# A change to a kernel

A Trainium2 kernel in raw Bass. Each change is traced through the code before it is run; then its result is given, and at the end why.

## The inputs

From the reference program:

~~~python
D_MODEL = 1024
BATCH = 1
SEQ = 256
DEPTH = 2
CTX_LEN = 256
GRID_W = 64
N_MOD = 9
D_FF = 2816
NORM_EPS = 1e-6
RWKV_HEAD = 64
D_RWKV = 3 * D_MODEL // 4
RWKV_HEADS = D_RWKV // RWKV_HEAD
DECAY_RANK = 64
ICLR_RANK = 64
GATE_RANK = 128
DECAY_SCALE = 0.606531
GN_EPS = 64e-5
D_FOURIER = D_MODEL // 4
FOURIER_GROUPS = 4
FOURIER_GROUP = D_FOURIER // FOURIER_GROUPS
D_A_IN = 3 * D_RWKV + DECAY_RANK + ICLR_RANK + GATE_RANK
D_EVEN_IN = D_A_IN + D_FOURIER
D_MIX_EVEN = D_RWKV + D_FOURIER
D_CONV = 3 * D_MODEL // 4
CONV_WIDTH = 31
POOL_WIDTHS = (2, 4, 8, 16)
D_POOL = D_MODEL // 4
POOL_GROUP = D_POOL // len(POOL_WIDTHS)
D_ODD_IN = 2 * D_CONV + D_POOL
D_MIX_ODD = D_CONV + D_POOL
DN_ALPHA = (2.0 * DEPTH) ** 0.25
DN_BETA = (8.0 * DEPTH) ** -0.25
LN_EPS = 1e-5
RG_WIDTH = D_MODEL
RG_BLOCKS = 16
RG_BLOCK = RG_WIDTH // RG_BLOCKS
CONV_W = 4
RG_C = 8.0
GLA_HEADS = 4
GLA_DK = (D_MODEL // 2) // GLA_HEADS
GLA_DV = D_MODEL // GLA_HEADS
GLA_RANK = 16
MLA_V = 128
def setup_inputs(seed=0):
    out = dict(first_inputs(seed))
    for name, value in second_inputs(seed + 1).items():
        if name != "x":
            out[name + "_2"] = value
    return out
def setup_inputs(seed=0):
    import zlib
    import numpy as np
    out = dict(_drawn_inputs(seed))
    spreads = {}
    factors = {'ctx': 3.627,
     'c_ctx': 5.616,
     'e_k_k': 6.907,
     'e_gn_w': 6.038,
     'e_gn_b': 8.0,
     'o_conv_b': 8.0,
     'o_cnorm_g': 4.989,
     'o_pool_scale': 3.985,
     'mod_b_2': 4.684,
     'conv_b_2': 8.0,
     'rg_ba_2': 31.733,
     'rg_bx_2': 8.0,
     'gla_wa2_2': 3.402,
     'gla_ba_2': 8.0,
     'gla_norm_g_2': 8.0,
     'q_norm_g_2': 8.0,
     'kv_norm_g_2': 8.0}
    for name, (base, spread) in spreads.items():
        noise = np.random.default_rng([zlib.crc32(name.encode()), seed]).standard_normal(out[name].shape)
        drawn = base * np.exp(spread * noise) if base else spread * noise
        out[name] = __import__('jax').numpy.asarray(drawn.astype(out[name].dtype))
    for name, factor in factors.items():
        out[name] = (out[name] * factor).astype(out[name].dtype)
    return out
~~~

## The kernel

This version passes the check below. Parts that the changes do not touch are left out, as marked.

~~~python
from contextlib import ExitStack
import numpy as np
import concourse.bass as bass
from concourse import mybir
ALU = mybir.AluOpType
ACT = mybir.ActivationFunctionType
AX = mybir.AxisListType
F32 = mybir.dt.float32
I32 = mybir.dt.int32
P = 128
D = 1024
DT = D // P
S = 256
# ... lines 14 to 18 left out
PRE = 4
PRE_COLS = 512
PRE_TILES = PRE * PRE_COLS // P
GROUP = 4
SLOT = FT * 2 * P
HD = 64
RT = 6
# ... lines 26 to 43 left out
def constant_table():
    parts, at, n = [], {}, 0
    def add(name, a):
        nonlocal n
        full = np.zeros((P, a.shape[1]), np.float32)
        full[:a.shape[0]] = a
        parts.append(full)
        at[name] = (n, a.shape[1])
        n += a.shape[1]
    add("ident", np.eye(P))
    add("ones", np.ones((P, P)))
# ... lines 55 to 61 stand in the diff
    for w in (2, 4, 8, 16):
        m = np.zeros((S, S))
# ... lines 64 to 69 left out
    up = [i[:, None] < i[None, :], i[:, None] > i[None, :]]
    eye = np.eye(HD, dtype=bool)
# ... lines 72 to 78 left out
    reset = np.ones((P, S))
# ... lines 80 to 86 left out
    f = (np.float32(10000.0) ** (-np.arange(h, dtype=np.float32) / np.float32(h))).astype(np.float32)
    add("freq", np.concatenate([f, f])[:, None])
# ... lines 89 to 98 stand in the diff
    def __init__(self, names):
        self.names = names
        self.first = [0]
        for of in names:
# ... lines 103 to 107 left out
        self.eng, self.sem, self.n = eng, sem, 0
# ... lines 109 to 115 left out
def build(nc, t, out, table_at, stop=None):
    stop = STOP if stop is None else stop
    with ExitStack() as ctx:
        def sb(name, shape, dt=F32):
            return ctx.enter_context(nc.sbuf_tensor(name, shape, dt))
        def sem(name):
            return ctx.enter_context(nc.semaphore(name))
# ... lines 123 to 125 left out
        X = sb("X", [P, 2, DT, S])
        Y = sb("Y", [P, DT, 2 * S])
        ARENA = sb("ARENA", [P, AR])
        W = [sb(f"W{i}", [P, SLOT]) for i in range(2)]
        ADAW = sb("ADAW", [P, 2, GROUP, D])
        CB = sb("CB", [P, 2, D])
        JUNK = sb("JUNK", [P, D])
        SIL = sb("SIL", [P, 2, 2 * S])
# ... lines 134 to 138 left out
        PSF = ctx.enter_context(nc.psum_tensor("PS", [P, 8 * 512], F32))
        PS = [PSF[:, 512 * i:512 * (i + 1)] for i in range(8)]
# ... lines 141 to 150 left out
        PIECES = 4
        def tab(name):
            a, n = table_at[name]
            return CT[:, a:a + n]
        def vec(name, i, n=1):
            a = VEC_AT[name] + i
            return VEC[:, a:a + n]
        ident, ones = tab("ident"), tab("ones")
        eps = {e: tab("eps")[:, k:k + 1] for k, e in enumerate(("rms", "gn", "ln", "rms2", "one", "zero", "halfpi"))}
# ... lines 160 to 167 left out
        s_acc = sem("modulation_group_done")
        s_junk = sem("products_thrown_away")
        s_w = [sem(f"weights_loaded{i}") for i in range(2)]
        s_mm = sem("dense_tile_done")
        s_ev = sem("dense_tile_read")
# ... lines 173 to 179 left out
        s_dve = sem("vector_chain")
        s_act = sem("scalar_chain")
        plan = []
        count = {"w": 0, "t": PRE, "silu": 0}
# ... lines 184 to 188 left out
            sec["ends"] = [sec["t0"] + tiles * (j + 1) for j in range(PAIRS)]
# ... lines 190 to 196 left out
        def proj(chunks):
            sec = dict(kind="proj", chunks=chunks, w0=count["w"], t0=count["t"])
            sec["ends"], n = [], sec["t0"]
            for _, tiles in chunks:
                n += len(tiles)
                sec["ends"].append(n)
            sec["t1"] = n
            count["w"] += len(chunks)
            count["t"] = n
            plan.append(sec)
            return sec
# ... lines 208 to 216 left out
        def wide(c, kt, cols=2 * P):
            return wslot(c)[:, 0:kt * cols].rearrange("p (k n) -> p k n", k=kt)
        HP = 2 * HD
        R_ = region(0, [RT, S])
        V_ = region(1536, [RT, S])
        K_ = region(3072, [RT, S])
        WA = region(4608, [S])
        GD = region(4864, [S])
        U_ = region(5120, [2, S])
        KD = [region(5632 + 1536 * d, [RT, S]) for d in range(2)]
        KA = [region(8704 + 1536 * d, [RT, S]) for d in range(2)]
        Q_ = [region(11776 + 1560 * d, [RT, 4, HD + 1]) for d in range(2)]
        ZP = region(14896, [2, S + 2])
# ... lines 230 to 251 stand in the diff
            return t_[:, UNIT * k:UNIT * (k + n)]
# ... lines 253 to 266 left out
        def half(g):
# ... lines 268 to 295 left out
        s_mix = sem("mixer_weights_loaded")
# ... lines 297 to 304 stand in the diff
        s_pf = [sem(f"first_product_done{t}") for t in range(NT)]
        s_vd = [sem(f"scan_vector_read{t}") for t in range(NT)]
        s_vf = [sem(f"first_product_masked{t}") for t in range(NT)]
        s_va = [sem(f"scan_scalar_read{t}") for t in range(NT)]
# ... lines 309 to 315 stand in the diff
                eng.wait_ge(s_pp[t], e_pe.after(n, e_pe.names[n][-1]))
# ... lines 317 to 352 stand in the diff
                c = sec["w0"] + j
                pe.wait_ge(s_w[c % 2], 32 * (c // 2 + 1))
                kt, n_ = src.shape[1], src.shape[2]
                for q in tiles:
                    pe.wait_ge(s_ev, idx - 3)
                    x = rhs(idx - sec["t0"])
                    m_ = min(P, n_ - q * P)
                    for k in range(kt):
                        last = mm(PS[idx % 4][0:m_, 0:S], wide(c, kt, n_)[:, k, q * P:q * P + m_], x(k),
                                  start=(k == 0), stop=(k == kt - 1))
                    last.then_inc(s_mm, 1)
                    idx += 1
        def rwkv_scan_pe(pe, mm, seq):
            lat = seq == 1
# ... lines 367 to 419 left out
            for n in range(n0, n0 + CH):
# ... lines 421 to 481 left out
                for t in range(NT):
# ... lines 483 to 485 left out
                    products(t, 1, True, (KHT, VT1), (BHT, UU1)).then_inc(s_pp[t], 1)
# ... lines 487 to 550 stand in the diff
                    c = n % CH if d == 0 else CH - 1 - n % CH
                    ex, inc = (0, 1) if d == 0 else (1, 0)
                    end = inc + (HD - 1 if d == 0 else 0)
# ... lines 554 to 574 left out
            for n in range(n0, n0 + CH):
# ... lines 576 to 594 left out
                for t in range(NT):
                    act.wait_ge(s_pp[t], e_pe.after(n, "KBT"))
                    A(part(KHT, t), flat(t, 1, 0), ACT.Copy)
                    A(part(BHT, t), flat(t, 1, 1), ACT.Copy, scale=-1.0).then_inc(s_va[t], 1)
# ... lines 599 to 617 left out
                    out(UU1, t, 0).then_inc(s_va[t], 1)
# ... lines 619 to 677 stand in the diff
                return tab(name).rearrange("p (d e) -> p d e", d=2).unsqueeze(1).to_broadcast([P, TQ, 2, HD])
# ... lines 679 to 685 left out
            def first_b(t, n):
                dve.wait_ge(s_pf[t], e_first.after(n, "B0"))
                of = flat(t, 1).rearrange("p (q d e) -> p q d e", q=TQ, d=2)
                V.tensor_tensor(cols4(MD)[:, qs(t)], of, mask("mblk"), ALU.mult).then_inc(s_vf[t], 1)
# ... lines 690 to 695 left out
            n0 = CH * seq
# ... lines 697 to 700 left out
            for n in range(n0, n0 + CH):
# ... lines 702 to 731 left out
                    out(Q1, t, 0).then_inc(s_vd[t], 1)
# ... lines 733 to 738 stand in the diff
                for t in range(NT):
# ... lines 740 to 747 left out
                for t in range(NT):
                    dve.wait_ge(s_pp[t], e_pe.after(n, "ST"))
                    if lat:
                        dve.wait_ge(s_pp[t], e_pe.after(n, "Y"))
# ... lines 752 to 757 left out
                    if lat:
                        for f in range(2):
                            c = n % CH if f == 0 else CH - 1 - n % CH
# ... lines 761 to 766 stand in the diff
            def chunk(n, d):
                c = n % CH if d == 0 else CH - 1 - n % CH
                return slice(c * HD, (c + 1) * HD)
# ... lines 770 to 816 left out
        def rwkv_dve(dve, V, link, ph):
            m = mixers["rwkv"]
            DS = 0.606531
            link(V.tensor_scalar(MU[:, 0], vec("e_mu", 0, 20), -1.0, 1.0, ALU.mult, ALU.add))
            link(V.tensor_scalar(MU[:, 1], vec("e_mu", 0, 20), 0.5, None, ALU.mult))
            link(V.tensor_scalar(OKA[:, :], vec("e_k_a", 0, RT), -1.0, 1.0, ALU.mult, ALU.add))
# ... lines 823 to 825 left out
            V.memset(Q_[0], 0.0).then_inc(s_shift, 1)
            dve.wait_ge(s_shift, 1)
# ... lines 828 to 922 stand in the diff
                idx = sec["t0"] + i
# ... lines 924 to 926 left out
            dve.wait_ge(s_ev, sec["t1"])
# ... lines 928 to 943 left out
        def conv_plan():
            w = t["o_w_in"][0].rearrange("(k p) n -> p k n", p=P)
            def cols(a):
                return w[:, :, a:a + 2 * P]
# ... lines 948 to 955 left out
            def first(sp):
                sp.wait_ge(s_ev, m["pin"]["t0"])
                for g in range(4):
                    sp.dma_start(POOLW[(g % 2) * HD:(g % 2 + 1) * HD, g // 2], t["o_pool_w"][0, g]).then_inc(s_cw, 16)
# ... lines 960 to 1113 left out
            def cols(a, n_=2 * P):
                return w[:, :, a:a + n_]
# ... lines 1116 to 1338 left out
                    ins = V.tensor_tensor_scan(BC[:, h], tab("reset"), LA[:, h], 0.0, ALU.mult, ALU.add)
# ... lines 1340 to 1637 left out
        mixers = {}
        few = [1, 0, 1, 1, 0, 1, 0, 1, 1, 0, 1] + [1] * 4
        F = [ffn(f1[0], d1[0], 2 * S, [2, 1, 1, 2, 1, 1, 2, 1, 1, 1, 1] + [3, 2, 2, 2], 0, 2, 0.5)]
# ... lines 1641 to 1651 left out
        ends = [e for sec in plan for e in sec["ends"]]
        group0 = 0
        for sec in F:
# ... lines 1655 to 1659 left out
        def add(kind, *args):
            phases.append((kind, *args))
# ... lines 1662 to 1664 left out
        def sum_squares(T, scale, e, centred=False):
# ... lines 1666 to 1735 left out
        def _(sp):
# ... lines 1737 to 1743 left out
            def load_gu(sec, j, u):
                c = sec["w0"] + u
                for g in range(2):
                    sp.dma_start(gate_up(c)[:, g], sec["gu"][:, :, bass.ds(j * (2 * P) + g * FF, 2 * P)])\
                      .then_inc(s_w[c % 2], 16)
            def load_down(sec, j, u):
                c = sec["w0"] + PAIRS + u
                for g in range(2):
                    ks = slice(g * PAIRS, (g + 1) * PAIRS)
                    sp.dma_start(wide(c, FT)[:, ks], sec["down"][:, ks, bass.ds(j * (2 * P), 2 * P)])\
                      .then_inc(s_w[c % 2], 16)
            for sec in plan:
                if sec["w0"] > last_chunk:
                    continue
                if sec["kind"] == "ffn":
# ... lines 1759 to 1762 left out
                    with steps(sp, 2, PAIRS - 1, 2) as j:
                        for u in range(2):
                            sp.wait_ge(s_mm, j * per + (base + per * (u - 1)))
# ... lines 1766 to 1771 left out
                else:
                    if "first" in sec:
                        sec["first"](sp)
                    for j, (src, tiles) in enumerate(sec["chunks"]):
# ... lines 1776 to 1778 left out
                        ns = slice(0, n)
                        halves = [(slice(0, kt // 2), ns), (slice(kt // 2, kt), ns)] if kt > 1 else \
# ... lines 1781 to 1786 stand in the diff
                ks = slice(DT // PIECES * i, DT // PIECES * (i + 1))
                sp.wait_ge(s_xr, n_final - PIECES + 1 + i)
                sp.dma_start(out[:, ks.start * S:ks.stop * S], X[:, 0, ks].rearrange("p k n -> p (k n)")).then_inc(s_out, 16)
            sp.wait_ge(s_out, 16 * PIECES)
        @block.gpsimd
        def _(pool):
            for g, (layer, tile) in enumerate(ADA_GROUPS):
# ... lines 1794 to 1805 stand in the diff
                    pool.wait_ge(s_acc, g - 1)
# ... lines 1807 to 1809 left out
        def _(pe):
# ... lines 1811 to 1823 left out
            def ffn(sec, n_y):
                T, w0, t0, per = sec["T"], sec["w0"], sec["t0"], sec["per"]
                def unit(u, dyn):
                    c = w0 + u
                    n_w = 32 * (c // 2 + 1)
                    pe.wait_ge(s_w[c % 2], n_w if dyn is None else dyn * 16 + n_w)
# ... lines 1830 to 1957 left out
        def _(dve):
# ... lines 1959 to 2087 left out
            def center(n_ns, n_x):
# ... lines 2089 to 2091 left out
                for i in range(PIECES):
                    x = X[:, 0, kt * i:kt * (i + 1)]
                    V.tensor_tensor(x, x, RS[:, 0:S].unsqueeze(1).to_broadcast([P, kt, S]),
                                    ALU.subtract).then_inc(s_xr, 1)
# ... lines 2096 to 2120 left out
            for ph in phases:
                kind, args = ph[0], ph[1:]
# ... lines 2123 to 2127 left out
                elif kind == "mix":
                    mixers[args[0]]["dve"](dve, V, link, ph)
                elif kind in ("gates", "rms", "scaled", "modulate", "center", "layer_norm"):
# ... lines 2131 to 2137 stand in the diff
    import concourse.bacc as bacc
    from concourse.bass_utils import run_bass_kernel_spmd
    nc = bacc.Bacc("TRN2", target_bir_lowering=False, num_devices=1)
    table, table_at = constant_table()
    arrays, t = {}, {}
    laid = {name: inputs[name] for name in INPUTS}
# ... lines 2144 to 2149 stand in the diff
    laid["xT"] = both.transpose(3, 0, 2, 1).reshape(P, 2 * DT * S)
    w = [np.asarray(a) for a in (*inputs["ada_w"], *inputs["mod_w_2"])]
# ... lines 2152 to 2164 left out
~~~

## The check

Each version is built for the chip and then run in the instruction-level simulator with its race detector on. The run must end, and the outputs must be finite and agree with the reference within bounds. A version can fail by a data race, a semaphore race, a deadlock, NaN or inf, wrong values, a read of memory that it has not written, or a refusal by the build. The simulator fills memory that was never written with NaN and refuses most reads of bytes that still belong to an earlier tile.

## Change 1, to the kernel above

~~~diff
--- before.py
+++ after.py
@@ -55,7 +55,7 @@
     half = np.kron(np.eye(2), np.ones((HD, HD)))
     add("half", half)
     a = 2 * np.pi * np.outer(np.arange(HD), np.arange(HD)) / HD
-    add("four_c", np.concatenate([np.kron(np.eye(2), np.cos(a)), np.kron(np.eye(2), np.sin(a))], 1) / np.sqrt(S * HD))
+    four_c = np.concatenate([np.kron(np.eye(2), np.cos(a)), np.kron(np.eye(2), np.sin(a))], 1) / np.sqrt(S * HD)
     b = 2 * np.pi * (np.outer(np.arange(S), np.arange(S)) % S) / S
     four_n = np.concatenate([np.cos(b)[:P], np.cos(b)[P:], -np.sin(b)[:P], -np.sin(b)[P:]], 1)
     pool = []
@@ -89,10 +89,13 @@
     q = np.arange(P)
     add("causal", np.concatenate([(np.arange(S)[None] > q[:, None]) * -3.0e38,
                                   (np.arange(S)[None] > q[:, None] + P) * -3.0e38], 1))
-    add("gla_mask", (i[:, None] <= i[None, :]).astype(float))
+    head = (np.arange(RT * P) // HD)[:, None] == np.arange(2 * RT)[None, :]
+    add("heads", head.reshape(RT, P, 2 * RT).transpose(1, 0, 2).reshape(P, RT * 2 * RT))
+    add("spread", head.T)
     add("eps", np.tile(np.array([[1e-6, 64e-5, 1e-5 / ALPHA ** 2, 1e-5, 1.0, 0.0, np.pi / 2]]), (P, 1)))
     at["resident"] = (0, n)
     add("four_n", four_n)
+    add("four_c", four_c)
     add("pool", np.concatenate(pool, 1))
     return np.concatenate(parts, 1).astype(np.float32), at
 class Events:
@@ -230,22 +233,22 @@
         P65 = region(15412, [4, HD + 1])
         SG = SIL[:, 0, :].rearrange("p (a b) -> p a b", a=2)
         TS = SIL[:, 1, 0:S]
-        T1 = W[0][:, 0:1536].rearrange("p (m t) -> p m t", m=RT)
-        T2 = W[1][:, 0:1536].rearrange("p (m t) -> p m t", m=RT)
-        WUP = W[0][:, 1536:3072].rearrange("p (d n) -> p d n", d=2)
+        CN = SIL[0:2 * RT, 1, S:2 * S]
         YF = Y[:, :, :].rearrange("p a b -> p (a b)")
-        GUP, FN = YF[:, 0:768], YF[:, 768:1792]
-        PT1 = YF[:, 1792:3328].rearrange("p (m t) -> p m t", m=RT)
-        PT2 = KA[0]
+        GUP, FN, FC = YF[:, 0:768], YF[:, 768:1792], YF[:, 1792:2048]
+        PT1 = YF[:, 2048:3584].rearrange("p (m t) -> p m t", m=RT)
+        PT2, BON = KA[0], KD[0]
         F1 = KA[1].rearrange("p m t -> p (m t)")[:, 0:1024].rearrange("p (a b c) -> p a b c", a=2, b=2)
         ZO = region(11776, [DT, S])
-        YO = X[:, 1, 0:RT]
+        YO, FO = X[:, 1, 0:RT], X[:, 1, RT:DT]
         MU = sb("MU", [P, 2, 20])
         OKA = sb("OKA", [P, RT])
         WC = sb("WC", [P, 2, RT, 2])
         NT, TQ, CH = 2, RT // 2, 4
         UNIT = RT * 2 * HD
         AWF = ADAW[:, :, :, :].rearrange("p a b c -> p (a b c)")
+        T1 = AWF[:, 0:RT * S].rearrange("p (m t) -> p m t", m=RT)
+        WUP_REST = AWF[:, 2 * GROUP * D - 512:2 * GROUP * D]
         CBF = CB[:, :, :].rearrange("p a b -> p (a b)")
         def unit(i, n=1):
             t_, k = (W[0], i) if i < 7 else (W[1], i - 7) if i < 14 else (AWF, i - 14) if i < 24 else (CBF, i - 24)
@@ -297,8 +300,11 @@
         s_shift = sem("tile_shifted")
         s_tanh = sem("tanh_ready")
         s_scan = sem("decay_scanned")
-        s_kk = sem("keys_scaled")
         s_sq2 = sem("key_squares_ready")
+        s_ka = sem("rates_scaled")
+        s_kd = sem("direction_keys_ready")
+        s_kp = sem("key_norm_product_done")
+        s_cn = sem("head_norms_inverted")
         s_feat = sem("features_ready")
         s_init = sem("scan_buffers_cleared")
         s_pp = [sem(f"scan_product_done{t}") for t in range(NT)]
@@ -309,7 +315,10 @@
         s_ex = [sem(f"exps_ready{t}") for t in range(NT)]
         s_po = [sem(f"scan_pool_done{t}") for t in range(NT)]
         s_post = sem("bonus_terms_ready")
+        s_pm = sem("post_product_done")
+        s_pd = sem("post_product_read")
         s_pa = sem("post_activations_ready")
+        s_zo = sem("mixed_heads_ready")
         def scan_over(eng, seq):
             n = CH * (seq + 1) - 1
             for t in range(NT):
@@ -317,36 +326,60 @@
                 eng.wait_ge(s_vd[t], e_dve.after(n, e_dve.names[n][-1]))
                 eng.wait_ge(s_va[t], e_act.after(n, "UU1"))
                 eng.wait_ge(s_po[t], e_pool.after(n, "ET2I"))
+        FRONT = [([18, 6, 7], [8, 9, 10, 11, 12, 13], [14, 15, 16, 17]),
+                 ([18, 19, 6, 7], [8, 9, 10, 11, 0, 1], [2, 3, 4, 5, 12, 13, 14, 15, 16, 17, 20, 21])]
+        SPREAD_AFTER = [1, 0]
+        def front_at(seq, t0):
+            first, middle, last = FRONT[seq]
+            at, n = {}, t0
+            for f in first:
+                at[f] = n
+                n += 1
+            for i, f in enumerate(middle):
+                at[f], at["up", 2 * i], at["up", 2 * i + 1] = n, n + 1, n + 3
+                n += 5
+            for f in last:
+                at[f] = n
+                n += 1
+            return at, n
         def rwkv_plan():
             w = t["e_w_in"][0].rearrange("(k p) n -> p k n", p=P)
-            def cols(a, n=2 * P):
-                return w[:, :, a:a + n]
-            m = dict(pa=proj([(cols(256 * j), [0, 1]) for j in range(3, 9)] + [(cols(2304, P), [0])]))
-            m["fa"] = count["t"]
-            count["t"] += 27
-            m["pb"] = proj([(cols(256 * j), [0, 1]) for j in range(11)])
-            m["fb"] = count["t"]
-            count["t"] += 27
-            m["post"] = count["t"]
-            count["t"] += 3 * 4 + 2 + 1
+            def front(seq):
+                at, end = front_at(seq, count["t"])
+                first, middle, last = FRONT[seq]
+                tiles = first + middle + last
+                chunks, ends = [], []
+                while tiles:
+                    n_ = 1 if seq == 0 and tiles[0] == 18 else 2
+                    a = tiles[0] * P
+                    chunks.append((w[:, :, a:a + n_ * P], list(range(n_))))
+                    ends.append(at[tiles[n_ - 1]] + 1)
+                    tiles = tiles[n_:]
+                sec = dict(kind="proj", chunks=chunks, w0=count["w"], t0=count["t"], t1=end, ends=ends, at=at)
+                count["w"] += len(chunks)
+                count["t"] = end
+                plan.append(sec)
+                return sec
+            m = dict(pa=front(0))
+            m["pb"] = front(1)
             wo = t["e_w_out"][0].rearrange("(k p) n -> p k n", p=P)
             m["pc"] = proj([(wo[:, :, 256 * j:256 * (j + 1)], [0, 1]) for j in range(4)])
             m["t1"] = count["t"]
-            m["pa"]["then"] = lambda sp: rwkv_ups(sp, m["pa"]["t1"])
+            def ups(sp):
+                sp.wait_ge(s_acc, F[1]["group0"])
+                sp.dma_start(JUNK[:, :], t["e_ups"][:, 0:D]).then_inc(s_mix, 16)
+                sp.dma_start(WUP_REST, t["e_ups"][:, D:2 * RT * P]).then_inc(s_mix, 16)
+            m["pa"]["after"] = {1: ups}
             m["pb"]["first"] = lambda sp: scan_over(sp, 0)
             m["pc"]["first"] = lambda sp: scan_over(sp, 1)
             def then(sp):
-                rwkv_ups(sp, m["pb"]["t1"])
+                sp.wait_ge(s_mm, m["pb"]["t1"])
                 sp.dma_start(GUP, t["e_g_up"][0]).then_inc(s_mix, 16)
                 a, n_ = table_at["four_n"]
-                sp.dma_start(FN, t["table"][:, a:a + n_]).then_inc(s_mix, 16)
+                sp.dma_start(YF[:, 768:2048], t["table"][:, a:a + n_ + table_at["four_c"][1]]).then_inc(s_mix, 16)
             m["pb"]["then"] = then
             m.update(pe=rwkv_pe, act=rwkv_act, dve=rwkv_dve)
             return m
-        def rwkv_ups(sp, t1):
-            sp.wait_ge(s_mm, t1)
-            sp.dma_start(WUP[0:HD], t["e_w_up"][0].rearrange("d r n -> r d n")).then_inc(s_mix, 16)
-            sp.dma_start(WUP[HD:P], t["e_a_up"][0].rearrange("d r n -> r d n")).then_inc(s_mix, 16)
         def proj_pe(pe, mm, sec, rhs):
             idx = sec["t0"]
             for j, (src, tiles) in enumerate(sec["chunks"]):
@@ -487,64 +520,99 @@
                     if lat:
                         pe.wait_ge(s_vd[t], e_dve.after(n, "UU0"))
                         products(t, 0, False, (MST, keys(n, 1)), (VT0, ARK), (UU0, ARB[n % 2])).then_inc(s_pp[t], 1)
+        def spread(mm, banks, done):
+            for g, b in enumerate(banks):
+                for q in range(2):
+                    last = mm(PS[b][:, q * S:(q + 1) * S], tab("spread")[0:2 * RT, (2 * g + q) * P:(2 * g + q + 1) * P], CN,
+                              start=True, stop=True)
+                last.then_inc(done, 1)
         def rwkv_pe(pe, mm, ph):
             m = mixers["rwkv"]
             pe.wait_ge(s_y, ph[2])
             for seq in range(2):
                 sec = m["pa" if seq == 0 else "pb"]
+                at = sec["at"]
+                first, middle, last = FRONT[seq]
+                order = first + middle + last
                 off = S if seq == 0 else 0
-                proj_pe(pe, mm, sec, lambda i: lambda k: Y[:, k, off:off + S])
-                idx = m["fa" if seq == 0 else "fb"]
-                pe.wait_ge(s_tanh, seq + 1)
-                pe.wait_ge(s_mix, 32 if seq == 0 else 96)
-                for d in range(2):
-                    for q in range(RT):
-                        for h in (slice(0, HD), slice(HD, P)):
-                            pe.wait_ge(s_ev, idx - 3)
-                            mm(PS[idx % 4][:, 0:S], WUP[h, d, q * P:(q + 1) * P], WA[h], start=True, stop=True)\
-                                .then_inc(s_mm, 1)
-                            idx += 1
+                def tile(f):
+                    n_ = order.index(f)
+                    j, q = ((n_ + 1) // 2, (n_ + 1) % 2) if seq == 0 and n_ else divmod(n_, 2)
+                    if seq == 0:
+                        j, q = (0, 0) if n_ == 0 else (1 + (n_ - 1) // 2, (n_ - 1) % 2)
+                    c = sec["w0"] + j
+                    pe.wait_ge(s_w[c % 2], 32 * (c // 2 + 1))
+                    pe.wait_ge(s_ev, at[f] - 3)
+                    cols = sec["chunks"][j][0].shape[2]
+                    for k in range(DT):
+                        last_ = mm(PS[at[f] % 4][:, 0:S], wide(c, DT, cols)[:, k, q * P:(q + 1) * P], Y[:, k, off:off + S],
+                                   start=(k == 0), stop=(k == DT - 1))
+                    last_.then_inc(s_mm, 1)
+                def up(i):
+                    w = JUNK[:, i * P:(i + 1) * P] if i < 8 else WUP_REST[:, (i - 8) * P:(i - 7) * P]
+                    for j, h in enumerate((slice(0, HD), slice(HD, P))):
+                        idx = at["up", i] + j
+                        pe.wait_ge(s_ev, idx - 3)
+                        mm(PS[idx % 4][:, 0:S], w[h], WA[h], start=True, stop=True).then_inc(s_mm, 1)
+                for f in first:
+                    tile(f)
+                for i, f in enumerate(middle):
+                    tile(f)
+                    if i == 0:
+                        pe.wait_ge(s_tanh, 1 if seq == 0 else 2)
+                        pe.wait_ge(s_mix, 32)
+                    up(2 * i)
+                    up(2 * i + 1)
                 pe.wait_ge(s_sq2, seq + 1)
-                for g in range(3):
-                    pe.wait_ge(s_ev, idx - 3)
-                    mm(PS[idx % 4][:, :], tab("half"), T1[:, 2 * g:2 * g + 2, :], start=True, stop=True).then_inc(s_mm, 1)
-                    idx += 1
-                pe.wait_ge(s_ev, idx)
+                for q in range(RT):
+                    last_ = mm(PS[4][0:2 * RT, 0:S], tab("heads")[:, 2 * RT * q:2 * RT * (q + 1)], T1[:, q],
+                               start=(q == 0), stop=(q == RT - 1))
+                last_.then_inc(s_kp, 1)
+                for i, f in enumerate(last):
+                    tile(f)
+                    if i == SPREAD_AFTER[seq]:
+                        pe.wait_ge(s_cn, seq + 1)
+                        spread(mm, (5, 6, 7), s_kp)
+                pe.wait_ge(s_ev, sec["t1"])
                 rwkv_scan_pe(pe, mm, seq)
                 scan_over(pe, seq)
-            idx = m["post"]
-            for r in range(3):
-                if r:
-                    pe.wait_ge(s_pa if r == 1 else s_post, 1)
-                for g in range(3):
-                    pe.wait_ge(s_ev, idx - 3)
-                    src = YO if r == 0 else PT1
-                    mm(PS[idx % 4][:, :], tab("half"), src[:, 2 * g:2 * g + 2, :], start=True, stop=True)\
-                        .then_inc(s_mm, 1)
-                    idx += 1
-            pe.wait_ge(s_pa, 2)
             for g in range(3):
-                pe.wait_ge(s_ev, idx - 3)
+                mm(PS[g][:, :], tab("half"), YO[:, 2 * g:2 * g + 2, :], start=True, stop=True).then_inc(s_pm, 1)
+            pe.wait_ge(s_post, 3)
+            for g in range(3):
+                mm(PS[3 + g][:, :], tab("half"), PT1[:, 2 * g:2 * g + 2, :], start=True, stop=True).then_inc(s_pm, 1)
+            pe.wait_ge(s_tanh, 3)
+            pe.wait_ge(s_mix, 64)
+            for g, b in enumerate((6, 7, 0)):
+                if b == 0:
+                    pe.wait_ge(s_pd, 1)
                 for q in range(2):
-                    last = mm(PS[idx % 4][:, q * S:(q + 1) * S], GUP[:, (2 * g + q) * P:(2 * g + q + 1) * P], GD,
+                    last = mm(PS[b][:, q * S:(q + 1) * S], GUP[:, (2 * g + q) * P:(2 * g + q + 1) * P], GD,
                               start=True, stop=True)
-                last.then_inc(s_mm, 1)
-                idx += 1
-            pe.wait_ge(s_ev, idx)
+                last.then_inc(s_pm, 1)
+            pe.wait_ge(s_pa, 1)
+            pe.wait_ge(s_pd, 4)
+            for q in range(RT):
+                last = mm(PS[3][0:2 * RT, 0:S], tab("heads")[:, 2 * RT * q:2 * RT * (q + 1)], PT2[:, q],
+                          start=(q == 0), stop=(q == RT - 1))
+            last.then_inc(s_pm, 1)
             for tt in range(2):
+                pe.wait_ge(s_pd, 2 + tt)
                 for g in range(2):
-                    last = mm(PS[idx % 4][:, g * S:(g + 1) * S], U_[:, g, tt * P:(tt + 1) * P], tab("four_c"),
-                              start=True, stop=True)
-                last.then_inc(s_mm, 1)
-                idx += 1
-            pe.wait_ge(s_ev, idx)
+                    last = mm(PS[1 + tt][:, g * S:(g + 1) * S], U_[:, g, tt * P:(tt + 1) * P], FC, start=True, stop=True)
+                last.then_inc(s_pm, 1)
+            pe.wait_ge(s_pd, 6)
+            pe.wait_ge(s_cn, 3)
+            spread(mm, (4, 5, 3), s_pm)
+            pe.wait_ge(s_pa, 4)
             for g in range(2):
                 for n_, (tt, sc_) in enumerate(((0, 0), (1, 0), (0, 1), (1, 1))):
-                    last = mm(PS[idx % 4][:, g * S:(g + 1) * S], F1[:, tt, g, sc_ * P:(sc_ + 1) * P],
+                    last = mm(PS[1][:, g * S:(g + 1) * S], F1[:, tt, g, sc_ * P:(sc_ + 1) * P],
                               FN[:, (2 * sc_ + tt) * S:(2 * sc_ + tt + 1) * S], start=(n_ == 0), stop=(n_ == 3))
-            last.then_inc(s_mm, 1)
-            pe.wait_ge(s_ev, m["pc"]["t0"])
-            proj_pe(pe, mm, m["pc"], lambda i: lambda k: ZO[:, k])
+            last.then_inc(s_pm, 1)
+            pe.wait_ge(s_zo, 1)
+            pe.wait_ge(s_pa, 5)
+            proj_pe(pe, mm, m["pc"], lambda i: lambda k: ZO[:, k] if k < RT else FO[:, k - RT])
         def rwkv_scan_act(act, A, seq):
             def exps(t, n):
                 for d in range(2):
@@ -619,59 +687,68 @@
         def rwkv_act(act, A, link, ph):
             m = mixers["rwkv"]
             nsh = 0
+            def target(f):
+                return R_[:, f] if f < 6 else K_[:, f - 6] if f < 12 else V_[:, f - 12] if f < 18 else WA if f == 18 else GD
             for seq in range(2):
                 sec = m["pa" if seq == 0 else "pb"]
-                n_tiles = sec["t1"] - sec["t0"]
-                for i in range(n_tiles):
-                    idx = sec["t0"] + i
-                    act.wait_ge(s_mm, idx + 1)
-                    if seq == 1 and i >= 20:
-                        A(U_[:, i - 20], PS[idx % 4][:, 0:S], ACT.Copy).then_inc(s_ev, 1)
-                        continue
+                at = sec["at"]
+                first, middle, last = FRONT[seq]
+                def tile(f):
+                    nonlocal nsh
+                    ps = PS[at[f] % 4][:, 0:S]
+                    act.wait_ge(s_mm, at[f] + 1)
+                    if f >= 20:
+                        A(U_[:, f - 20], ps, ACT.Copy).then_inc(s_ev, 1)
+                        return
                     act.wait_ge(s_shift, max(nsh, 1))
                     nsh += 1
-                    A(ZP[:, nsh % 2, 1:S + 1], PS[idx % 4][:, 0:S], ACT.Copy).then_inc(s_ev, 1)
-                act.wait_ge(s_shift, nsh + 1)
-                A(WA[0:HD], WA[0:HD], ACT.Tanh).then_inc(s_tanh, 1)
-                idx = m["fa" if seq == 0 else "fb"]
-                for d in range(2):
-                    for q in range(RT):
-                        i = 12 * seq + 6 * d + q
-                        act.wait_ge(s_mm, idx + 1)
-                        if i >= 2:
-                            act.wait_ge(s_scan, i - 1)
-                        A(SG[:, i % 2], PS[idx % 4][:, 0:S], ACT.Sigmoid, bias=vec("e_w0", RT * d + q))\
-                            .then_inc(s_ev, 1)
-                        act.wait_ge(s_mm, idx + 2)
-                        A(KA[d][:, q], PS[(idx + 1) % 4][:, 0:S], ACT.Sigmoid, bias=vec("e_a0", RT * d + q))\
-                            .then_inc(s_ev, 1)
-                        idx += 2
-                act.wait_ge(s_kk, seq + 1)
-                A(T1, K_, ACT.Square).then_inc(s_sq2, 1)
-                for g in range(3):
+                    A(ZP[:, nsh % 2, 1:S + 1], ps, ACT.Copy, scale=MU[:, 1, f:f + 1])
+                    A(target(f), ps, ACT.Copy, scale=MU[:, 0, f:f + 1]).then_inc(s_ev, 1)
+                def up(i):
+                    d, q = divmod(i, RT)
+                    idx = at["up", i]
                     act.wait_ge(s_mm, idx + 1)
-                    A(T2[:, 2 * g:2 * g + 2], PS[idx % 4][:, :].rearrange("p (a b) -> p a b", a=2), ACT.Sqrt)\
-                        .then_inc(s_ev, 1)
-                    idx += 1
-                act.wait_ge(s_feat, seq + 1)
+                    if 12 * seq + i >= 2:
+                        act.wait_ge(s_scan, 12 * seq + i - 1)
+                    A(SG[:, i % 2], PS[idx % 4][:, 0:S], ACT.Sigmoid, bias=vec("e_w0", i)).then_inc(s_ev, 1)
+                    act.wait_ge(s_mm, idx + 2)
+                    A(KA[d][:, q], PS[(idx + 1) % 4][:, 0:S], ACT.Sigmoid, bias=vec("e_a0", i)).then_inc(s_ev, 1)
+                for i, f in enumerate(first):
+                    tile(f)
+                    if f == 18:
+                        act.wait_ge(s_shift, nsh + 1)
+                        A(WA[0:HD], WA[0:HD], ACT.Tanh).then_inc(s_tanh, 1)
+                    if f == 19:
+                        act.wait_ge(s_shift, nsh + 1)
+                        A(GD, GD, ACT.Sigmoid).then_inc(s_tanh, 1)
+                for i, f in enumerate(middle):
+                    tile(f)
+                    if f == 11:
+                        n_keys = nsh
+                    up(2 * i)
+                    up(2 * i + 1)
+                act.wait_ge(s_shift, n_keys + 1)
+                for q in range(RT):
+                    ins = A(T1[:, q], K_[:, q], ACT.Square, scale=vec("e_k_k", q))
+                ins.then_inc(s_sq2, 1)
+                for i, f in enumerate(last):
+                    tile(f)
+                    if i == 0:
+                        act.wait_ge(s_kp, 4 * seq + 1)
+                        A(CN, PS[4][0:2 * RT, 0:S], ACT.Sqrt).then_inc(s_kp, 1)
+                act.wait_ge(s_scan, 12 * (seq + 1))
                 rwkv_scan_act(act, A, seq)
                 scan_over(act, seq)
-            act.wait_ge(s_ev, m["post"] + 3)
-            A(PT1, YO, ACT.Square).then_inc(s_pa, 1)
-            idx = m["post"] + 3
-            for g in range(3):
-                act.wait_ge(s_mm, idx + 1)
-                ins = A(PT2[:, 2 * g:2 * g + 2], PS[idx % 4][:, :].rearrange("p (a b) -> p a b", a=2), ACT.Sqrt,
-                        bias=eps["gn"], scale=1.0 / HD)
-                ins.then_inc(s_ev, 1)
-                idx += 1
-            A(GD, GD, ACT.Sigmoid).then_inc(s_pa, 1)
-            idx = m["post"] + 12
+            act.wait_ge(s_pd, 3)
+            A(PT2, YO, ACT.Square).then_inc(s_pa, 1)
+            act.wait_ge(s_pm, 10)
+            A(CN, PS[3][0:2 * RT, 0:S], ACT.Sqrt, bias=eps["gn"][0:2 * RT], scale=1.0 / HD).then_inc(s_pa, 1)
             for tt in range(2):
-                act.wait_ge(s_mm, idx + 1)
-                A(F1[:, tt], PS[idx % 4][:, :].rearrange("p (a b) -> p a b", a=2), ACT.Copy).then_inc(s_ev, 1)
-                idx += 1
-        def rwkv_scan_dve(dve, V, seq):
+                act.wait_ge(s_pm, 11 + tt)
+                A(F1[:, tt], PS[1 + tt][:, :].rearrange("p (a b) -> p a b", a=2), ACT.Copy).then_inc(s_pa, 1)
+            act.wait_ge(s_pm, 16)
+            A(FO, PS[1][:, :].rearrange("p (a b) -> p a b", a=2), ACT.Copy).then_inc(s_pa, 1)
+        def rwkv_scan_dve(dve, V, link, seq):
             lat = seq == 1
             eye = tab("eye64")
             def mask(name):
@@ -733,6 +810,13 @@
                 for t in range(NT):
                     dve.wait_ge(s_pp[t], e_pe.after(n, "TI"))
                     out(TI, t, 0).then_inc(s_vd[t], 1)
+                if lat and n - n0 < 3:
+                    two = slice(2 * (n - n0), 2 * (n - n0) + 2)
+                    link(V.tensor_tensor(PT1[:, two], KD[0][:, two], KD[1][:, two], ALU.add))
+                    link(V.tensor_tensor(PT1[:, two], PT1[:, two], R_[:, two], ALU.mult))
+                    for q in range(two.start, two.stop):
+                        ins = V.tensor_scalar(PT1[:, q], PT1[:, q], vec("e_r_k", q), None, ALU.mult)
+                    ins.then_inc(s_post, 1)
                 if more:
                     for t in range(NT):
                         first_b(t, n + 1)
@@ -761,6 +845,20 @@
                             y = YO[:, qs(t), c * HD:(c + 1) * HD]
                             ins = V.tensor_tensor(y, outs(t, 0)[:, :, f], y, ALU.add)
                         ins.then_inc(s_vd[t], 1)
+        def rwkv_keys_pool(pool, seq):
+            at = mixers["rwkv"]["pa" if seq == 0 else "pb"]["at"]
+            G = nc.gpsimd
+            before = 0 if seq == 0 else sum(f < 20 for of in FRONT[0] for f in of)
+            order = [f for of in FRONT[seq] for f in of if f < 20]
+            for i in range(2 * RT):
+                d, q = divmod(i, RT)
+                pool.wait_ge(s_ev, at["up", i] + 2)
+                pool.wait_ge(s_shift, before + order.index(6 + q) + 2)
+                G.tensor_scalar(KD[d][:, q], KA[d][:, q], vec("e_k_a", q), OKA[:, q:q + 1], ALU.mult, ALU.add)\
+                    .then_inc(s_ka, 1)
+                pool.wait_ge(s_ka, 2 * RT * seq + i + 1)
+                G.tensor_tensor(KD[d][:, q], KD[d][:, q], K_[:, q], ALU.mult).then_inc(s_kd, 1)
+            pool.wait_ge(s_kd, 2 * RT * (seq + 1))
         def rwkv_scan_pool(pool, seq):
             lat = seq == 1
             G = nc.gpsimd
@@ -828,95 +926,83 @@
             nsh = 0
             for seq in range(2):
                 sec = m["pa" if seq == 0 else "pb"]
-                kinds = list(range(6, 19)) if seq == 0 else list(range(20))
-                for i, f in enumerate(kinds):
-                    idx = sec["t0"] + i
+                at = sec["at"]
+                first, middle, last = FRONT[seq]
+                def tile(f):
+                    nonlocal nsh
+                    if f >= 20:
+                        return
                     nsh += 1
                     z = ZP[:, nsh % 2]
                     o = R_[:, f] if f < 6 else K_[:, f - 6] if f < 12 else V_[:, f - 12] if f < 18 else WA if f == 18 \
                         else GD
-                    dve.wait_ge(s_ev, idx + 1)
+                    dve.wait_ge(s_ev, at[f] + 1)
                     link(V.tensor_tensor(TS, z[:, 0:S], z[:, 2:S + 2], ALU.add))
-                    link(V.tensor_scalar(o, z[:, 1:S + 1], MU[:, 0, f:f + 1], None, ALU.mult))
-                    V.scalar_tensor_tensor(o, TS, MU[:, 1, f:f + 1], o, ALU.mult, ALU.add).then_inc(s_shift, 1)
+                    V.tensor_tensor(o, TS, o, ALU.add).then_inc(s_shift, 1)
                     dve.wait_ge(s_shift, nsh + 1)
-                idx = m["fa" if seq == 0 else "fb"]
-                for d in range(2):
-                    for q in range(RT):
-                        i = 12 * seq + 6 * d + q
-                        dve.wait_ge(s_ev, idx + 1)
-                        link(V.tensor_tensor_scan(TS, tab("reset"), SG[:, i % 2], 0.0, ALU.mult, ALU.add))
-                        ts4 = TS.rearrange("p (c e) -> p c e", c=4)
-                        if d == 0:
-                            V.tensor_scalar(Q_[0][:, q, :, 1:HD + 1], ts4, -DS, None, ALU.mult).then_inc(s_scan, 1)
-                        else:
-                            link(V.tensor_scalar(P65[:, :, 1:HD + 1], ts4, -DS, None, ALU.mult))
-                            V.tensor_tensor(Q_[1][:, q], P65[:, :, HD:HD + 1].to_broadcast([P, 4, HD + 1]), P65,
-                                            ALU.subtract).then_inc(s_scan, 1)
-                        dve.wait_ge(s_scan, i + 1)
-                        idx += 2
-                dve.wait_ge(s_ev, idx)
-                for d in range(2):
-                    for q in range(RT):
-                        ins = V.tensor_scalar(KD[d][:, q], KA[d][:, q], vec("e_k_a", q), OKA[:, q:q + 1], ALU.mult,
-                                              ALU.add)
-                    link(ins)
-                    link(V.tensor_tensor(KD[d], KD[d], K_, ALU.mult))
-                for q in range(RT):
-                    ins = V.tensor_scalar(K_[:, q], K_[:, q], vec("e_k_k", q), None, ALU.mult)
-                ins.then_inc(s_kk, 1)
-                idx += 3
-                dve.wait_ge(s_kk, seq + 1)
-                dve.wait_ge(s_ev, idx)
-                link(V.tensor_scalar(T2, T2, 1e-12, None, ALU.max))
-                link(V.reciprocal(T2, T2))
-                link(V.tensor_tensor(K_, K_, T2, ALU.mult))
+                def up(i):
+                    d, q = divmod(i, RT)
+                    dve.wait_ge(s_ev, at["up", i] + 1)
+                    link(V.tensor_tensor_scan(TS, tab("reset"), SG[:, i % 2], 0.0, ALU.mult, ALU.add))
+                    ts4 = TS.rearrange("p (c e) -> p c e", c=4)
+                    if d == 0:
+                        V.tensor_scalar(Q_[0][:, q, :, 1:HD + 1], ts4, -DS, None, ALU.mult).then_inc(s_scan, 1)
+                    else:
+                        link(V.tensor_scalar(P65[:, :, 1:HD + 1], ts4, -DS, None, ALU.mult))
+                        V.tensor_tensor(Q_[1][:, q], P65[:, :, HD:HD + 1].to_broadcast([P, 4, HD + 1]), P65,
+                                        ALU.subtract).then_inc(s_scan, 1)
+                    dve.wait_ge(s_scan, 12 * seq + i + 1)
+                for f in first:
+                    tile(f)
                 if seq == 1:
-                    link(V.memset(YO, 0.0))
-                V.tensor_tensor(KA[0], KA[0], K_, ALU.mult)
-                V.tensor_tensor(KA[1], KA[1], K_, ALU.mult).then_inc(s_feat, 1)
-                dve.wait_ge(s_feat, seq + 1)
-                rwkv_scan_dve(dve, V, seq)
+                    V.memset(YO, 0.0)
+                for i, f in enumerate(middle):
+                    tile(f)
+                    up(2 * i)
+                    up(2 * i + 1)
+                for i, f in enumerate(last):
+                    tile(f)
+                    if i == 0:
+                        dve.wait_ge(s_kp, 4 * seq + 2)
+                        link(V.tensor_scalar(CN, CN, 1e-12, None, ALU.max))
+                        V.reciprocal(CN, CN).then_inc(s_cn, 1)
+                    if i == SPREAD_AFTER[seq] + 1:
+                        dve.wait_ge(s_kd, 12 * (seq + 1))
+                        dve.wait_ge(s_kp, 5 * (seq + 1))
+                        for q in range(RT):
+                            ins = V.scalar_tensor_tensor(K_[:, q], K_[:, q], vec("e_k_k", q),
+                                                         PS[5 + q // 2][:, (q % 2) * S:(q % 2 + 1) * S], ALU.mult, ALU.mult)
+                        link(ins)
+                        V.tensor_tensor(KA[0], KA[0], K_, ALU.mult)
+                        V.tensor_tensor(KA[1], KA[1], K_, ALU.mult).then_inc(s_feat, 1)
+                        dve.wait_ge(s_feat, seq + 1)
+                rwkv_scan_dve(dve, V, link, seq)
                 scan_over(dve, seq)
-            idx = m["post"]
             for g in range(3):
-                dve.wait_ge(s_mm, idx + 1)
+                dve.wait_ge(s_pm, g + 1)
                 yg = YO[:, 2 * g:2 * g + 2]
-                pv = PS[idx % 4][:, :].rearrange("p (a b) -> p a b", a=2)
-                ins = V.scalar_tensor_tensor(yg, pv, -1.0 / HD, yg, ALU.mult, ALU.add)
-                ins.then_inc(s_ev, 1)
-                idx += 1
-            dve.wait_ge(s_ev, idx)
-            dve.wait_ge(s_ev, idx + 3)
-            idx += 3
-            link(V.reciprocal(PT2, PT2))
-            link(V.tensor_tensor(YO, YO, PT2, ALU.mult))
+                pv = PS[g][:, :].rearrange("p (a b) -> p a b", a=2)
+                V.scalar_tensor_tensor(yg, pv, -1.0 / HD, yg, ALU.mult, ALU.add).then_inc(s_pd, 1)
+            for g in range(3):
+                dve.wait_ge(s_pm, 4 + g)
+                pv = PS[3 + g][:, :].rearrange("p (a b) -> p a b", a=2)
+                V.tensor_tensor(BON[:, 2 * g:2 * g + 2], V_[:, 2 * g:2 * g + 2], pv, ALU.mult).then_inc(s_pd, 1)
+            dve.wait_ge(s_pa, 2)
+            V.reciprocal(CN, CN).then_inc(s_cn, 1)
+            dve.wait_ge(s_pd, 6)
+            dve.wait_ge(s_pm, 9)
             for q in range(RT):
-                ins = V.tensor_scalar(YO[:, q], YO[:, q], vec("e_gn_w", q), vec("e_gn_b", q), ALU.mult, ALU.add)
+                gate = PS[(6, 7, 0)[q // 2]][:, (q % 2) * S:(q % 2 + 1) * S]
+                V.scalar_tensor_tensor(YO[:, q], YO[:, q], vec("e_gn_w", q), gate, ALU.mult, ALU.mult)
+                ins = V.scalar_tensor_tensor(BON[:, q], BON[:, q], vec("e_gn_b", q), gate, ALU.add, ALU.mult)
             link(ins)
-            link(V.tensor_tensor(PT1, KD[0], KD[1], ALU.add))
-            link(V.tensor_tensor(PT1, PT1, R_, ALU.mult))
-            for q in range(RT):
-                ins = V.tensor_scalar(PT1[:, q], PT1[:, q], vec("e_r_k", q), None, ALU.mult)
-            ins.then_inc(s_post, 1)
-            dve.wait_ge(s_post, 1)
-            for g in range(3):
-                dve.wait_ge(s_mm, idx + 1)
-                pv = PS[idx % 4][:, :].rearrange("p (a b) -> p a b", a=2)
-                V.tensor_tensor(PT2[:, 2 * g:2 * g + 2], V_[:, 2 * g:2 * g + 2], pv, ALU.mult).then_inc(s_ev, 1)
-                idx += 1
-            dve.wait_ge(s_ev, idx)
-            link(V.tensor_tensor(YO, YO, PT2, ALU.add))
-            for g in range(3):
-                dve.wait_ge(s_mm, idx + 1)
-                pv = PS[idx % 4][:, :].rearrange("p (a b) -> p a b", a=2)
-                V.tensor_tensor(ZO[:, 2 * g:2 * g + 2], YO[:, 2 * g:2 * g + 2], pv, ALU.mult).then_inc(s_ev, 1)
-                idx += 1
-            idx += 2
-            dve.wait_ge(s_mm, idx + 1)
-            V.tensor_copy(ZO[:, 6:8], PS[idx % 4][:, :].rearrange("p (a b) -> p a b", a=2)).then_inc(s_ev, 1)
-            idx += 1
-            dve.wait_ge(s_ev, idx)
+            for g, b in enumerate((4, 5, 3)):
+                dve.wait_ge(s_pm, 13 + g)
+                yg = YO[:, 2 * g:2 * g + 2]
+                pv = PS[b][:, :].rearrange("p (a b) -> p a b", a=2)
+                link(V.tensor_tensor(yg, pv, yg, ALU.mult))
+                ins = V.tensor_tensor(ZO[:, 2 * g:2 * g + 2], yg, BON[:, 2 * g:2 * g + 2], ALU.add)
+            ins.then_inc(s_zo, 1)
             proj_add(dve, V, m["pc"])
         def proj_add(dve, V, sec):
             for i in range(DT):
@@ -1781,6 +1867,8 @@
                             [(slice(0, 1), slice(0, n // 2)), (slice(0, 1), slice(n // 2, n))]
                         for ks, cs in halves:
                             sp.dma_start(wide(c, kt, n)[:, ks, cs], src[:, ks, cs]).then_inc(s_w[c % 2], 16)
+                        if j in sec.get("after", {}):
+                            sec["after"][j](sp)
                     if "then" in sec:
                         sec["then"](sp)
             for i in range(PIECES):
@@ -1794,12 +1882,11 @@
                 if g == 0:
                     pool.wait_ge(s_mm, PRE)
                 if g == F[1]["group0"]:
-                    pool.wait_ge(s_feat, 1)
-                    rwkv_scan_pool(pool, 0)
-                    scan_over(pool, 0)
-                    pool.wait_ge(s_feat, 2)
-                    rwkv_scan_pool(pool, 1)
-                    scan_over(pool, 1)
+                    for seq in range(2):
+                        rwkv_keys_pool(pool, seq)
+                        pool.wait_ge(s_feat, seq + 1)
+                        rwkv_scan_pool(pool, seq)
+                        scan_over(pool, seq)
                     for i, name in enumerate(("c", "c_2")):
                         pool.dma_start(CB[:, i], t[name].to_broadcast([P, D])).then_inc(s_c2, 16)
                 if g >= 2:
@@ -2131,7 +2218,7 @@
                     dict(gates=gates, rms=rms, scaled=scaled, modulate=modulate, center=center,
                          layer_norm=layer_norm)[kind](*args)
 INPUTS = ["ffn1_w_gu", "ffn1_w_down", "ffn2_w_gu", "ffn2_w_down", "ffn_in_2", "ffn_out_2",
-          "e_w_in", "e_w_up", "e_a_up", "e_g_up", "e_w_out", "o_w_in", "o_pool_w", "o_w_out", "positions_2",
+          "e_w_in", "e_g_up", "e_w_out", "o_w_in", "o_pool_w", "o_w_out", "positions_2",
           "even_w_in_2", "rg_wa_2", "rg_wx_2", "gla_wa2_2", "even_w_out_2", "odd_w_in_2", "w_q_up_2", "w_kv_up_2",
           "odd_w_out_2"]
 def kernel(**inputs):
@@ -2144,6 +2231,8 @@
     for name in ("c", "c_ctx", "c_2"):
         laid[name] = np.asarray(inputs[name]).reshape(1, D)
     laid["table"] = table
+    ups = [np.asarray(inputs[name])[0].transpose(1, 0, 2).reshape(HD, 2 * RT * P) for name in ("e_w_up", "e_a_up")]
+    laid["e_ups"] = np.concatenate(ups, 0)
     rows = np.concatenate([np.asarray(inputs[name]).reshape(-1, P) for name, _ in VEC_LIST], 0)
     laid["vectors"] = rows.T
     both = np.stack([np.asarray(inputs[name]).reshape(S, DT, P) for name in ("x", "ctx")])
~~~

### Trace

1. Hunks in order.
- Table: `four_c` moves after `resident`; `gla_mask` goes; `heads` (72 columns) and `spread` (12 rows, 768 columns) arrive.
- Regions: `CN = SIL[0:12, 1, S:2S]`; `T1` moves to `AWF[0:1536]`; `WUP_REST` is `AWF[7680:8192]`; `PT1` moves to `YF[:, 2048:3584]`; `FC`, `BON`, `FO` are new.
- Semaphores: `s_kk` goes; `s_ka`, `s_kd`, `s_kp`, `s_cn`, `s_pm`, `s_pd`, `s_zo` arrive.
- Plan: `FRONT` and `front_at` interleave projection tiles with the `up` products; the ups load into JUNK and `WUP_REST`.
- PE: `spread`; heads product into bank 4; spread into banks 5, 6, 7; the post part uses fixed banks.
- ACT: scaled copies into `ZP` and the target; Sqrt into `CN`; the wait before the scan becomes `s_scan`.
- DVE: `PT1` computed inside the scan; the key scale reads banks 5 to 7.
- Pool: `rwkv_keys_pool` builds `KD`. SP gains `after`. Inputs gain `e_ups`.

2. Do the new regions overlap scan buffers? `UNIT` = 6*2*64 = 768. Units 14 to 23 fill `AWF` 0 to 7680, so `WUP_REST` lies outside them. `T1` shares units 14 and 15. In seq 1 ACT rewrites `T1` only after `scan_over(act, 0)`, so the first scan's uses are finished. `CN` sits beside `TS` (columns 0 to 256) without overlap.

3. Is the ups load safe on JUNK and ADAW? `sp.wait_ge(s_acc, F[1]["group0"])` waits for all earlier modulation groups, and the pool halts at that group until both scans end. PE waits `s_mix` 32 for two DMAs of 16 each. The later `s_mix` 64 counts `GUP` and the `FN`/`FC` load. `YF[:, 768:2048]` is 1280 columns, which is 1024 + 256.

4. Tile order. For seq 0, `first` gives 18, 6, 7 at t0, t0+1, t0+2. Then 8 is at t0+3, up 0 at t0+4 and t0+5, up 1 at t0+6 and t0+7, and 9 at t0+8. The last middle tile, 13, is at t0+28 with up 11 at t0+31 and t0+32, and the last group starts at t0+33. PE and ACT walk the same order, so `s_mm` and `s_ev` each count in step. In `tile`, the second assignment to `j, q` for seq 0 gives chunk 0 for tile 18 and pairs afterwards, as in `front`.

5. Shift counts. `s_shift` is 1 after the memset and m+1 after tile m. Before ACT writes tile n it waits n-1, so tile n-2 has released its `ZP` half. The pool's `before + order.index(6 + q) + 2` for seq 1 and q = 0 is 13 + 2 + 2 = 17, meaning tile 16, the third of seq 1 (order 18, 19, 6). That is correct.

6. Tanh counts: seq 0 makes `s_tanh` 1; in seq 1 tile 18 makes it 2 and `GD` 3. The PE waits of 1, 2 and 3 fit.

7. Now `s_kp`, which both PE and ACT increment. In each sequence the heads product gives 1 (`last_.then_inc(s_kp, 1)`), ACT's Sqrt into `CN` gives 1, and `spread` gives 3, because `last.then_inc(done, 1)` stands inside the loop over banks. That makes 5 a sequence, which agrees with `dve.wait_ge(s_kp, 5 * (seq + 1))`.

8. Seq 0: ACT waits 1 (heads done), DVE waits 2 (heads and Sqrt), and the scale waits 5. All are right.

9. Seq 1 begins at 5: heads make 6, Sqrt makes 7, spread makes 10. ACT waits `4 * seq + 1` = 5, already met by seq 0. Does ACT then read bank 4 too soon? Just before, `tile(f)` waits `s_mm` at `at[2] + 1`. PE issues the heads product ahead of that tile, and the Trainium skill (TensorE: Matmul & The Clock Gate) states that matmuls start and complete in program order. The bank 4 read is therefore covered by the tile wait.

10. DVE waits `4 * seq + 2` = 6 in seq 1. The sixth increment is PE's heads product, not ACT's Sqrt. Does something else order DVE's `V.tensor_scalar(CN, CN, 1e-12, None, ALU.max)` after `A(CN, PS[4][0:2 * RT, 0:S], ACT.Sqrt)`? DVE's latest ACT-related wait is `s_ev` at `at[2] + 1`, incremented by the copy that ACT issues before Sqrt. The next, `s_shift`, is DVE's own. `s_kd` comes only later, from the pool, and carries no Sqrt.

11. So in seq 1 ACT writes `CN` while DVE may read and overwrite it, with no path between them. The chain goes on: DVE's reciprocal raises `s_cn` to 2, PE passes `pe.wait_ge(s_cn, seq + 1)` and `spread` reads `CN`, still not ordered after Sqrt. Both DVE and ACT touch the 12 partitions and 256 columns of `CN`. Engines are independent and synchronise only through semaphores (Trainium Architecture). The missing edge exists on every schedule.

12. Could this count as a semaphore race instead? Before the Sqrt, ACT's `s_mm` wait already follows the heads product, so the sixth increment is always PE's. The wait has one definite meeting increment; it is just one short. The conflict is over memory.

13. Post part: `s_pm` runs 3, 6, 9, 10, 12, 15, 16, against waits at 1 to 6, 9, 10, 11, 12, 13 to 15 and 16. `s_pd` reaches 6, `s_pa` 5 and `s_cn` 3. These agree. Bank 0 is reused after `s_pd` 1, bank 3 after 4, and banks 4 and 5 after 6.

14. Another place: in seq 0 `s_feat` rises before DVE shifts tile 17, and PE starts the scan on `s_ev` alone, so readers of `V_` rest on waits in scan lines left out. Whether GLA still names `gla_mask` is likewise left out. Neither is claimed.

15. Weighing: operands and memories look legal in the printed lines, and the waits let every engine advance. The certain fault is the seq 1 wait on `s_kp`, where 6 admits DVE to `CN` before the Sqrt that would make 7. Values might survive by timing, but the race detector should report `CN` as unordered between ACT and DVE. The forecast is a data race.

Verdict before the run: it fails with a data race (chance of passing: 5 in 100).

### Result

The version failed with a data race.

~~~text
RaceCondition: Single-core race (core 0)
READ(SIL) without proper synchronization with prior op WRITE(SIL) which is Activation instruction #328, but this READ is only synchronized with Activation instructions through #327.
Prior Instruction I-11478 : ACT Activation wait:S[key_norm_product_done]>=5 out=[dt.float32@SIL_set+768:[[1024, 12], [1, 256]]] in=[dt.float32@PS_set+2048:[[4096, 12], [1, 256]], 0, 1, 0] func=ActivationFunctionType.Sqrt  update:S[key_norm_product_done]++1
Current Instruction I-13578 : DVE TensorScalarPtr wait:S[key_norm_product_done]>=6 out=[dt.float32@SIL_set+768:[[1024, 12], [1, 256]]] in=[dt.float32@SIL_set+768:[[1024, 12], [1, 256]], 0.000000000001] op0=AluOpType.max reverse0=False op1=AluOpType.bypass reverse1=False apply_transpose=False is_tensor_scalar_addr=False is_scalar_tensor_tensor=False is_tensor_tensor_scan=False negate_second_output=False  update:S[vector_chain]++1
~~~

## Trying a fix

Steps 9 to 11 found this. The message's Sqrt, I-11478, waits for 5, and DVE's max on `CN`, I-13578, waits for 6, both from the stride `4 * seq`. The semaphore gains 5 a sequence, so both need `5 * seq`, giving 6 and 7.

~~~diff
--- before.py
+++ after.py
@@ -735,5 +735,5 @@
                     tile(f)
                     if i == 0:
-                        act.wait_ge(s_kp, 4 * seq + 1)
+                        act.wait_ge(s_kp, 5 * seq + 1)
                         A(CN, PS[4][0:2 * RT, 0:S], ACT.Sqrt).then_inc(s_kp, 1)
                 act.wait_ge(s_scan, 12 * (seq + 1))
@@ -964,5 +964,5 @@
                     tile(f)
                     if i == 0:
-                        dve.wait_ge(s_kp, 4 * seq + 2)
+                        dve.wait_ge(s_kp, 5 * seq + 2)
                         link(V.tensor_scalar(CN, CN, 1e-12, None, ALU.max))
                         V.reciprocal(CN, CN).then_inc(s_cn, 1)
~~~

Seq 0 keeps 1, 2 and 5. In seq 1 ACT waits 6, the heads product, and DVE waits 7, which needs the Sqrt; the spread follows through `s_cn` and reaches 10. Neither wait needs a later increment, so no deadlock arises. The remaining risk is a second fault after this point: `s_feat` rises in seq 1 before tiles 4, 5 and 12 to 17 are shifted, and the scan's own waits are left out. A pass is likely. Chance of passing: 84 in 100.

The patched version passed the check.

The run confirms the strides: with 6 and 7 in the second sequence, no race or other fault is reported. The patch cures the fault and gives up no safe overlap, because ACT's 6 was already implied by the `s_mm` wait; only DVE's 7 adds order. No run tested the ACT line alone, so its need is not proven. The patched version was not run on a chip. The printed lines show no other wait to mend.

## Why change 1 failed

The deciding rule is the Trainium skill's (Trainium Architecture): engines run in parallel and only semaphores order them. A count orders a reader after a producer only when it cannot be reached before the producer is done, through the producer's own increment or through one that is ordered after it.

Before the change, ACT's Sqrt into `T2` raised `s_ev` and `dve.wait_ge(s_ev, idx)` counted all three of its increments. A chip would have the same missing order and could use stale norms (not run).

The trace in hindsight. The forecast before the run was right, and steps 7 to 11 decided it. Step 9 rightly finds ACT's own early wait harmless, since `s_mm` at `at[2] + 1` covers the heads product. Step 3's safety for JUNK and ADAW leans on `s_acc` increments that are left out. Step 14's doubts, `V_` in sequence 0 and `gla_mask`, also rest on left-out lines. The patched version carries both, with the late tiles of sequence 1 that the try's forecast adds, and raised no complaint. The pass shows that no line that was built looks up `gla_mask`, which is no longer in the table. For `V_` and the late tiles it is the race detector's word alone, since the lines that order them are left out.

To carry over. When a semaphore is raised more than once per trip of a loop, by one engine or by several, add up its increments per trip and compare with the factor in every wait. Then check, from the second trip on, which engine's increment meets each wait.
